# A change to a kernel

A Trainium2 kernel in raw Bass. Each change is traced through the code before it is run; then its result is given, and at the end why.

## The inputs

From the reference program:

~~~python
D_MODEL = 1024
BATCH = 1
SEQ = 256
DEPTH = 2
N_EVEN = (DEPTH + 1) // 2
N_ODD = DEPTH // 2
DN_ALPHA = (2.0 * DEPTH) ** 0.25
DN_BETA = (8.0 * DEPTH) ** -0.25
LN_EPS = 1e-5
NEG = -1e30
Q_BLOCK = 128
GM_WIDTH = D_MODEL // 2
GM_GROUPS = 4
GM_GROUP_DIM = GM_WIDTH // GM_GROUPS
GM_CHUNK = 128
MLA_HEADS = 8
MLA_NOPE = 64
MLA_ROPE = 32
MLA_V = 64
MLA_Q_RANK = D_MODEL // 4
MLA_KV_RANK = D_MODEL // 8
ROPE_BASE = 10000.0
AB_IN = 2 * GM_WIDTH + MLA_Q_RANK + MLA_KV_RANK + MLA_ROPE
AB_MIX = GM_WIDTH + MLA_HEADS * MLA_V
AB_SPLITS = (GM_WIDTH, 2 * GM_WIDTH, 2 * GM_WIDTH + MLA_Q_RANK,
             2 * GM_WIDTH + MLA_Q_RANK + MLA_KV_RANK)
NSA_HEADS = 16
NSA_GROUPS = 2
NSA_HPG = NSA_HEADS // NSA_GROUPS
NSA_DH = 64
NSA_CMP_LEN = 32
NSA_CMP_STRIDE = 16
NSA_CMP_HIDDEN = 256
NSA_SEL_LEN = 64
NSA_TOPK = 8
NSA_SEL_QBLOCK = 64
NSA_WINDOW = 512
NSA_BRANCHES = 3
NSA_KV = NSA_GROUPS * NSA_DH
C_MIX = NSA_HEADS * NSA_DH
NSA_FORCE = 1e4
MOE_GROUPS = 4
def setup_inputs(seed=0):
    out = dict(first_inputs(seed))
    for name, value in second_inputs(seed + 1).items():
        if name != "x":
            out[name + "_2"] = value
    return out
def setup_inputs(seed=0):
    import zlib
    import numpy as np
    out = dict(_drawn_inputs(seed))
    spreads = {}
    factors = {'ab_gm_ln_b': 7.038,
     'ab_mla_q_norm': 5.566,
     'ab_mla_kv_norm': 3.625,
     'c_cmp_pos': 3.972,
     'c_gate_b': 5.108,
     'moe_b_rg': 5.027,
     'moe_b_re': 5.488,
     'norm_mix_2': 7.652,
     'norm_ffn_2': 3.483,
     'attn_q_norm_2': 8.0,
     'attn_k_norm_2': 8.0,
     'moe_b_rg_2': 7.678,
     'moe_b_re_2': 6.547,
     'final_norm_2': 2.834}
    for name, (base, spread) in spreads.items():
        noise = np.random.default_rng([zlib.crc32(name.encode()), seed]).standard_normal(out[name].shape)
        drawn = base * np.exp(spread * noise) if base else spread * noise
        out[name] = __import__('jax').numpy.asarray(drawn.astype(out[name].dtype))
    for name, factor in factors.items():
        out[name] = (out[name] * factor).astype(out[name].dtype)
    return out
~~~

## The kernel

This version passes the check below. Parts that the changes do not touch are left out, as marked.

~~~python
from contextlib import ExitStack
import numpy as np
import concourse.bass as bass
from concourse import mybir
F32 = mybir.dt.float32
I32 = mybir.dt.int32
ALU = mybir.AluOpType
ACT = mybir.ActivationFunctionType
AX = mybir.AxisListType
P = 128
D = 1024
TOK = 256
TT = TOK // P
KC = D // P
NEG = -1e30
RING = 6
DEEP = 9
SLOT = 4096
FILL = 32
NG, EPG = 4, 8
NE = NG * EPG
CAP = 32
SIDE = P // CAP
ROUNDS = NE // SIDE
MAXPASS = TOK // CAP
START = 1
# ... lines 27 to 30 left out
FN1, FN2 = D // 4, D // 2
ALPHA = (2.0 * 2) ** 0.25
LN_EPS, RMS_EPS = 1e-5, 1e-6
CONSTS = 9
class Phase:
    def __init__(self, kind, layer, fn=0):
        self.kind, self.layer, self.fn = kind, layer, fn
        self.slot0 = 0
        self.moe = 0
        self.xt = 0
        self.h = 0
        self.ln = 0
# ... lines 43 to 47 left out
def run_parts(fn, i):
    if fn == FN1:
# ... lines 50 to 55 stand in the diff
def ring_places(plan):
    places = []
    last = {}
    uses = [0] * DEEP
    for ph in plan:
        if ph.kind == "moe":
            own = sorted(range(RING), key=lambda i: last.get(i, -1))
            lent = list(range(RING, DEEP))
            order = own[:4] + lent + own[4:] if ph.fn == FN1 else own[:4] + lent[:2] + own[4:] + lent[2:]
            for i in lent:
# ... lines 66 to 73 stand in the diff
    return places
def moe_slots(fn):
    return (2 * D * fn * SIDE + fn * D * SIDE) // (P * SLOT)
def build_model(nc, a, out, plan):
    at = ring_places(plan)
    with ExitStack() as ctx:
        def sb(name, shape, dt=F32):
            return ctx.enter_context(nc.sbuf_tensor(name, shape, dt))
        def sem(name):
            return ctx.enter_context(nc.semaphore(name))
        ring = sb("ring", [P, RING, SLOT])
        X = sb("X", [P, TT, D])
        XT = sb("XT", [P, KC, TOK])
        HM = sb("HM", [P, TT, D])
        gain = sb("gain", [P, D])
        shift = sb("shift", [P, D])
        mod = sb("mod", [P, 6 * D])
        mod_rows = sb("mod_rows", [P, 512])
        select = sb("select", [P, 16])
        early_rows = sb("early", [P, D])
# ... lines 94 to 96 left out
        work = sb("work", [P, 11248])
        wr = sb("wr", [P, KC, 4 + NE])
        br = sb("br", [4 + NE, 1])
        ident = sb("ident", [P, P])
        ones = sb("ones", [P, P])
        zeros = sb("zeros", [P, P])
        before = sb("before", [P, P])
# ... lines 104 to 107 left out
        stat = sb("stat", [P, 64])
# ... lines 109 to 111 left out
        acc = ctx.enter_context(nc.psum_tensor("acc", [P, TT, D], F32))
        pa = ctx.enter_context(nc.psum_tensor("pa", [P, 2, 512], F32))
        pb = ctx.enter_context(nc.psum_tensor("pb", [P, 2, 512], F32))
# ... lines 115 to 118 left out
        freed = sem("slot_freed")
        h_ready = sem("h_ready")
        xt_ps = sem("xt_ps")
        xt_ready = sem("xt_ready")
        vec = sem("vec_step")
        eps_added = sem("eps_added")
        squared = sem("squared")
        x_ready = sem("x_ready")
        poo = sem("pool_step")
        ln_loaded = sem("ln_loaded")
        ln_used = sem("ln_used")
        var_ready = sem("var_ready")
        rstd_ready = sem("rstd_ready")
        mix_done = sem("mix_done")
        small = sem("small_loaded")
        result_ready = sem("result_ready")
        out_done = sem("out_done")
        phase_done = sem("phase_done")
        S = {}
# ... lines 138 to 148 left out
        def slot(q):
            i = at[q].slot
            return ring[:, i, :] if i < RING else lent[i - RING]
# ... lines 152 to 160 left out
        def bc(v, shape):
            return v.to_broadcast(shape)
# ... lines 163 to 165 left out
            def take(self, *shape, rows=P):
                n = 1
                for s in shape:
                    n *= s
                v = self.t[0:rows, self.at:self.at + n]
                self.at += n
                assert self.at <= self.t.shape[1], (self.at, self.t.shape)
                if len(shape) == 1:
                    return v
                names = " ".join(f"d{i}" for i in range(len(shape)))
                return v.rearrange(f"p ({names}) -> p {names}", **{f"d{i}": s for i, s in enumerate(shape) if i})
# ... lines 177 to 180 left out
        def by_chunk(v):
            return v[:, :, :].rearrange("p a (k c) -> p (a k) c", c=P)
        def input_wait(eng, ph, t=TT - 1):
# ... lines 184 to 188 left out
        def transpose_tensor(pe, src, ph=None):
            for t in range(TT):
                if ph:
                    input_wait(pe, ph, t)
                dst = by_chunk((pa, pb)[t])
                for k in range(KC):
                    last = nc.tensor.transpose(dst[:, k, :], src[:, t, k * P:(k + 1) * P], ident[:, :])
                last.then_inc(xt_ps, 1)
        def transpose_scalar(act, n, dst):
            act.wait_ge(xt_ps, 2 * n + 1)
            nc.scalar.copy(dst[:, :, 0:P], by_chunk(pa)).then_inc(xt_ready, 1)
        def transpose_vector(dve, n, dst):
            dve.wait_ge(xt_ps, 2 * n + 2)
            nc.vector.tensor_copy(dst[:, :, P:TOK], by_chunk(pb)).then_inc(xt_ready, 1)
        def gain_pool(pool, n, g, b=None):
# ... lines 204 to 209 left out
            pool.dma_start(shift[:, :], b.partition_broadcast(P)).then_inc(ln_loaded, 16)
        class Tally:
            def __init__(self):
                self.n = 0
            def next(self):
                self.n += 1
                return self.n
        served, awaited, squares = Tally(), Tally(), Tally()
        def pow_pool(pool, cols, eps=None):
            n = served.next()
            pool.wait_ge(var_ready, n)
            x = stat[:, cols]
            if eps is not None:
                nc.gpsimd.tensor_scalar(x, x, eps, None, ALU.add).then_inc(eps_added, 1)
                pool.wait_ge(eps_added, n)
# ... lines 225 to 234 stand in the diff
        def ln_vector(dve, ph, link, mixed=False):
            dve.wait_ge(ln_loaded, 32 * (ph.ln + 1))
# ... lines 237 to 254 left out
        def mod_of(i):
            return mod[:, i * D:(i + 1) * D]
        def square_scalar(act, x, col, to=junk, ready=var_ready):
            nc.scalar.activation(to, x, ACT.Square, scale=float(D) ** -0.5, accum_out=stat[:, col:col + 1]).then_inc(squared, 1)
            act.wait_ge(squared, squares.next())
            act.sem_inc(ready, 1)
        def squares_scalar(act, first, to=junk):
            for t in range(TT):
                act.wait_ge(x_ready, first + t + 1)
                square_scalar(act, X[:, t, :], 32 + t, to)
        def scale_vector(dve, ln, link, which):
# ... lines 266 to 274 stand in the diff
                to = by_partition(to, FN2)
                halves = [(x[:, h], s[:, h], m[:, h], to[:, h]) for h in range(FN2 // FN1)]
# ... lines 277 to 283 left out
            dve.wait_ge(h_ready, h)
        def gated_vector(dve, link, which, t, n):
            link(nc.vector.tensor_tensor(HM[:, t, :], acc[:, t, :], mod_of(which)[:, :], ALU.mult))
            nc.vector.tensor_tensor(X[:, t, :], X[:, t, :], HM[:, t, :], ALU.add).then_inc(x_ready, 1)
# ... lines 288 to 294 stand in the diff
                gated_vector(dve, link, 2, t, ph.x0 + t + 1)
                modulate_vector(dve, link, 3, t, TT * (nxt.h - 1) + t + 1)
        area = Area(work)
# ... lines 298 to 314 left out
        R = [{n: sem(f"{n}{k}") for n in (
            "p_ready", "pw_ready", "rank_next", "gathered", "xg_copied", "pwt_ps", "pwt_copied", "silu_done", "hh_ready", "ht_ps", "ht_copied", "y_copied", "added")} for k in ("", "_x")]
# ... lines 317 to 437 left out
        def round_sync(sp, ph, g, wait_free, fills, slot_of, inc):
            gate, up, down = moe_names(ph)
# ... lines 440 to 442 left out
            rows = SLOT // (2 * SIDE * ph.fn)
            for i in range(n):
                dst = slot_of(i)
                wait_free(i)
                if i < n - n_down:
                    for m, w in enumerate((gate, up)):
# ... lines 449 to 451 left out
                        sp.dma_start(dst[:, m * SLOT // 2:(m + 1) * SLOT // 2].rearrange("p (j f) -> p j f", j=SIDE), src).then_inc(fills(i), inc)
                else:
                    for m in range(2):
# ... lines 455 to 461 stand in the diff
                    for k in range(KC):
                        for j in range(SIDE):
                            if k == 0 and j % 2 == 0:
                                wait_full(2 * m + j // 2)
                            at = j % 2 * RUN + k * fn
# ... lines 467 to 472 stand in the diff
                    s0 = 4 * half + 2 * m
                    for q in range(KC // 2):
                        k = half * KC // 2 + q
                        for j in range(SIDE):
                            if q == 0 and j % 2 == 0:
                                wait_full(s0 + j // 2)
                            at = j % 2 * RUN + q * fn
                            last = nc.tensor.matmul(hbank[m][j * CAP:(j + 1) * CAP, :], m_xg[:, k, j * CAP:(j + 1) * CAP],
                                                    slot_of(s0 + j // 2)[:, at:at + fn], start=(k == 0), stop=(k == KC - 1))
                    last.then_inc(free[0], 2 * free[1])
        def whole_down_tensor(pe, ph, wait_full, free, slot_of):
            n_down = ph.fn // P
            n_up = moe_slots(ph.fn) - n_down
            for c in range(n_down):
                for h in range(2):
                    for j in range(SIDE):
# ... lines 489 to 492 left out
                        last = nc.tensor.matmul(pa[j * CAP:(j + 1) * CAP, h, :], m_ht[:, c, j * CAP:(j + 1) * CAP],
# ... lines 494 to 500 stand in the diff
            n_up = moe_slots(fn) - n_down
            xg_ps = pa[:, :, :].rearrange("p a (k c) -> p (a k) c", c=P)
            hbank = (pb[:, 0, 0:fn], pb[:, 1, 0:fn])
            pe.wait_ge(r["p_ready"], t + 1 + START)
# ... lines 505 to 516 left out
            pe.wait_ge(r["pwt_copied"], t + 1 + START)
# ... lines 518 to 524 stand in the diff
                for q in range(rows):
                    k = c * rows + q
# ... lines 527 to 531 left out
            pe.wait_ge(r["hh_ready"], t + 1 + START)
            for c in range(n_down):
                hh = m_hh[:, c // 2 * FN1:(c // 2 + 1) * FN1].rearrange("p (f c) -> p f c", c=2)[:, :, c % 2]
                last = nc.tensor.transpose(pb[:, 0, c * P:(c + 1) * P], hh, ident[:, :])
# ... lines 536 to 541 stand in the diff
                held = slot_of(n_up + c).rearrange("p (j f) -> p j f", j=SIDE)
# ... lines 543 to 546 left out
                last.then_inc(*free)
            pe.wait_ge(r["y_copied"], 2 * (t + 1) + START)
            for tt in range(TT):
                for h in range(2):
# ... lines 551 to 565 stand in the diff
            shape = [P, TT, SIDE, CAP]
            dve.wait_ge(r["rank_next"], t + START)
            dve.wait_ge(r["gathered"], t + START)
            one = m_p.rearrange("p t (j s) -> p t j s", j=SIDE)
            gated = m_pw.rearrange("p t (j s) -> p t j s", j=SIDE)
            v.tensor_tensor(one, bc(iota[:, :].unsqueeze(1).unsqueeze(1), shape),
                            bc(m_rank[:, :, ex].unsqueeze(3), shape), ALU.is_equal).then_inc(r["p_ready"], 1)
            dve.wait_ge(r["p_ready"], t + 1 + START)
            dve.wait_ge(r["pwt_ps"], t + START)
            v.tensor_tensor(gated, one, bc(m_w[:, :, ex].unsqueeze(3), shape), ALU.mult).then_inc(r["pw_ready"], 1)
            v.tensor_scalar(m_rank[:, :, ex], m_rank[:, :, ex], float(CAP), None, ALU.subtract).then_inc(r["rank_next"], 1)
            dve.wait_ge(r["gathered"], t + 1 + START)
# ... lines 578 to 583 stand in the diff
            dve.wait_ge(r["ht_ps"], t + 1 + START)
            v.tensor_copy(m_ht[:, 0:fn // P, :], pb[:, 0, 0:fn].rearrange("p (c s) -> p c s", s=P)).then_inc(r["ht_copied"], 1)
            freed_all(dve)
            v.tensor_copy(m_yg[:, 4:8, :], pa[:, 1, :].rearrange("p (k c) -> p k c", c=P)).then_inc(r["y_copied"], 1)
# ... lines 588 to 605 left out
        def moe_tensor(pe, ph):
            n = moe_slots(ph.fn)
            router_tensor(pe, ph)
# ... lines 609 to 615 stand in the diff
            unit = UNITS // n
            with pe.If(more > 0):
                pe.wait_ge(R[0]["y_copied"], 2 * ROUNDS * (ph.moe + 1) + START)
# ... lines 619 to 624 left out
        def moe_other(eng, ph, body, last=False):
            n = moe_slots(ph.fn)
            up = n - ph.fn // P
# ... lines 628 to 670 left out
        MODC = 6 * D // 512
        CTXC = 2 * D // 512
# ... lines 673 to 684 stand in the diff
            done = 0
            for l in range(layer + 1):
                for m in range(n % 2, MODC if l < layer else n + 1, 2):
                    done += 32 if l == 0 and m < CTXC else 16
            return done
# ... lines 690 to 693 left out
        def w_mod_sync(sp, ph, layer):
            w = a["w_mod_2"][layer]
            for n in range(MODC):
                q = ph.slot_mod + n
                dst = slot(q).rearrange("p (k c) -> p k c", k=KC)
# ... lines 699 to 705 left out
        def between(block, ph, layer, early):
            def step(eng, i):
                n = early + i // 2
                if i % 2 and n < MODC:
                    block(eng, ph, layer, n, early)
            return step
# ... lines 712 to 729 left out
        def rows_pool(pool, layer, early):
# ... lines 731 to 733 left out
            for n in range(MODC):
                pool.wait_ge(part_copied, MODC * layer + n + 1)
                part = d_part(n, early)
# ... lines 737 to 780 stand in the diff
            for i in range(n):
                dst = slot(q0 + i)[:, 0:kk * width].rearrange("p (k c) -> p k c", k=kk)
# ... lines 783 to 785 left out
        area = Area(work)
        area.at = 6144
# ... lines 788 to 883 left out
                        v.tensor_tensor(sums, sums, sp["gate"](j), ALU.mult).then_inc(s_gated, 1)
# ... lines 885 to 891 left out
        def out_tensor(pe, ph, q0):
# ... lines 893 to 905 left out
            last.then_inc(freed, 1)
            pe.wait_ge(freed, q0 + 2)
            pe.sem_inc(mix_done, 1)
# ... lines 909 to 920 stand in the diff
        g_rope = rope[:, :].rearrange("p (t s a e) -> p t s a e", t=TT, s=2, a=2)
# ... lines 922 to 927 stand in the diff
        q_ready, qt_ps, qt_copied = sem("queries_ready"), sem("queries_t_ps"), sem("queries_t_copied")
# ... lines 929 to 947 left out
        TURN_AT = {5: 0, 6: 1}
        def second_heads(h):
            return acc[:, 0, 512:D].rearrange("p (k c) -> p k c", c=P), g_q[:, 4 * h:4 * h + 4, P:TOK]
        def gqa_sync(sp, ph):
            stream_sync(sp, a["attn_w_qkv_2"][0], ph.slot0, 4, 2, D + 2 * NKV * HD)
            w_mod_sync(sp, ph, 1)
            stream_sync(sp, a["attn_w_o_2"][0], ph.slot_mod + MODC, 2, 4, D)
        def gqa_pool(pool, ph):
            tile_pows(pool, RMS_EPS)
            pow_pool(pool, slice(32, 48))
            for t in range(TT):
                pow_pool(pool, slice(16 * t, 16 * t + 16))
            rows_pool(pool, 1, None)
            next_router_pool(pool, ph)
# ... lines 962 to 982 stand in the diff
                for h in range(2):
                    last = nc.tensor.matmul(acc[:, 1, h * 512:(h + 1) * 512], XT[:, k, 0:P], w_of(k)[:, h * 512:(h + 1) * 512],
# ... lines 985 to 1019 left out
                    last.then_inc(qt_ps, 1)
# ... lines 1021 to 1028 stand in the diff
            nc.scalar.copy(HM[:, 0, :], acc[:, 1, :]).then_inc(q_copied, 1)
            act.wait_ge(kt_ps, 1)
            nc.scalar.copy(g_kt[:, 0:2, :], pa[:, :, :]).then_inc(kt_copied, 1)
# ... lines 1032 to 1037 left out
            def extra(act, i):
                if i in BLOCK_AT:
                    block_scalar(act, ph, 1, BLOCK_AT[i], None)
                if i in TURN_AT:
                    turned, to = second_heads(TURN_AT[i])
                    act.wait_ge(qt_ps, 2 + TURN_AT[i])
                    nc.scalar.mul(to, turned, HD ** -0.5).then_inc(qt_copied, 1)
            att_scalar(act, ph, gqa_spec(extra))
# ... lines 1046 to 1074 stand in the diff
            link(v.tensor_reduce(stat[:, 32:48], sq, AX.X, ALU.add))
            v.tensor_scalar(stat[:, 32:48], stat[:, 32:48], 1.0 / HD, RMS_EPS, ALU.mult, ALU.add).then_inc(var_ready, 1)
# ... lines 1077 to 1128 left out
        area = Area(work)
# ... lines 1130 to 1133 left out
        f_copied = [sem(f"dft_copied{i}") for i in range(2)]
        def fourier_sync(sp, ph):
# ... lines 1136 to 1143 stand in the diff
                    pool.wait_ge(rows_moved[n % 2], rows_count(1, n))
                pool.dma_start(early_rows[:, :].rearrange("p (t n) -> p t n", t=TT), a["dft"].rearrange("(t p) n -> p t n", p=P)).then_inc(f_loaded, 16)
                gain_pool(pool, plan[ph.i + 2].ln, a["norm_mix_2"][1])
        def context_pow(pool):
            pool.wait_ge(cx_var, TT)
            cx = stat[:, 34:34 + TT]
            nc.gpsimd.tensor_scalar(cx, cx, RMS_EPS, None, ALU.add).then_inc(cx_rstd, 1)
            pool.wait_ge(cx_rstd, 1)
            nc.gpsimd.tensor_tensor(cx, cx, half[:, 0:TT], ALU.pow).then_inc(cx_rstd, 1)
# ... lines 1153 to 1155 left out
        def fourier_tensor(pe, ph):
# ... lines 1157 to 1172 left out
                                                f_a[:, 2 * g + i, s * TOK:(s + 1) * TOK], start=(i + s == 0), stop=(i + s == 2))
# ... lines 1174 to 1179 stand in the diff
                nc.scalar.copy(f_a[:, c, 0:TOK], ps[:, 0:TOK])
                nc.scalar.mul(f_a[:, c, TOK:], ps[:, TOK:], -1.0).then_inc(f_copied[1], 1)
            act.wait_ge(f_done, 1)
# ... lines 1183 to 1190 stand in the diff
                dve.wait_ge(f_ps, c + 1)
# ... lines 1192 to 1210 left out
        area = Area(work)
# ... lines 1212 to 1215 left out
        area.at = 8720
# ... lines 1217 to 1232 left out
        area = Area(work)
        area.at = 6144
# ... lines 1235 to 1456 left out
        SH, SG, SD = 16, 2, 64
        CL, CS = 32, 16
        NB = TOK // CS - CL // CS + 1
# ... lines 1460 to 1469 left out
        area = Area(work)
# ... lines 1471 to 1559 left out
            def w_of(k):
                return slot(ph.slot0 + 2 + k // 2)[:, 0:2 * C_IN].rearrange("p (k c) -> p k c", k=2)[:, k % 2, :]
# ... lines 1562 to 1753 left out
        def _(pool):
            tables_pool(pool, Link(pool, poo))
            for ph in plan:
                if ph.kind == "moe":
# ... lines 1758 to 1761 left out
                    else:
# ... lines 1763 to 1770 stand in the diff
                gain_pool(pool, last_ph.ln + 1, a["final_norm_2"])
                tile_pows(pool, RMS_EPS)
        @block.tensor
        def _(pe):
            pe.sem_inc(xfreed, CREDIT)
            for r in R:
                for s in r.values():
                    pe.sem_inc(s, START)
            for ph in plan:
# ... lines 1780 to 1787 stand in the diff
                if ph.kind == "moe":
# ... lines 1789 to 1792 left out
                    transpose_scalar(act, ph.xt, XT)
# ... lines 1794 to 1802 stand in the diff
        def _(dve):
# ... lines 1804 to 1807 left out
            for ph in plan:
# ... lines 1809 to 1820 stand in the diff
                    dict(ab=ab_vector, nsa=nsa_vector, gqa=gqa_vector, fourier=fourier_vector)[ph.kind](dve, ph, link)
                dve.sem_inc(phase_done, 1)
                if ph.i + 1 < len(plan) and ph.fn == FN1 and plan[ph.i + 1].kind == "mod":
                    dve.sem_inc(x_ready, TT)
            if final:
                dve.wait_ge(ln_loaded, 32 * (last_ph.ln + 2))
                for t in range(TT):
                    rstd_wait(dve)
                    nc.vector.scalar_tensor_tensor(X[:, t, :], X[:, t, :], stat[:, 32 + t:33 + t], gain[:, :], ALU.mult, ALU.mult).then_inc(result_ready, 1)
# ... lines 1830 to 1836 stand in the diff
        block1 = kind in ("ab", "nsa") or fn == FN1
        if not block1 and kind != "mod":
            h += 1
        ph.narrow = sum(q.fn == FN1 for q in plan)
# ... lines 1841 to 1854 stand in the diff
        ln += kind not in ("mod", "gqa")
        ph.lnh = h
        h += block1
        ph.mix = mix
# ... lines 1859 to 1861 left out
        ph.x0 = x
# ... lines 1863 to 1910 left out
~~~

## The check

Each version is built for the chip and then run in the instruction-level simulator with its race detector on. The run must end, and the outputs must be finite and agree with the reference within bounds. A version can fail by a data race, a semaphore race, a deadlock, NaN or inf, wrong values, a read of memory that it has not written, or a refusal by the build. The simulator fills memory that was never written with NaN and refuses most reads of bytes that still belong to an earlier tile. The race detector takes semaphore waits and drains, with what follows from them, as order. Queue order serves between TensorE's matmuls and transposes, except in the row-tile case below; on another engine it does not order a compute instruction's write after an earlier compute instruction's read, whatever the distance. It also counts as data races, when nothing orders them, two engines on one PSUM bank and 32-partition quadrant, reads included; two matmuls from different row tiles of one tiling mode into one bank and quadrant; and two Pool instructions in which different Q7 cores both read or both write the same 16 partitions, the cores being counted from each operand's start partition. A wait on an engine's compute instruction covers its earlier compute instructions. Most reads of SBUF or PSUM bytes last written under another tensor's name are refused, padding included.

## Change 1, to the kernel above

~~~diff
--- before.py
+++ after.py
@@ -50,6 +50,12 @@
         return [(i // 2, 2 * (i % 2), 0), (i // 2, 2 * (i % 2) + 1, 0)]
     half, w, pair = (i // 4, i // 2 % 2, i % 2) if i < 8 else ((i - 8) // 2, 2, i % 2)
     return [(w, 2 * pair, half), (w, 2 * pair + 1, half)]
+RETIRED = {1: (6, 7, 8), 2: (8,)}
+MOD_ROWS = {1: {0: (12, 13), 1: (14, 15), **{g: (2 * g - 4, 2 * g - 3) for g in range(2, 8)}},
+            2: {g: (2 * g - 2, 2 * g - 1) for g in range(1, 6)}, 3: {0: (10, 11)}}
+ROWS_BY = {"gqa": 16, "fourier": 26}
+def rows_before(moe, g):
+    return sum(len(ns) for m in MOD_ROWS for h, ns in MOD_ROWS[m].items() if (m, h) < (moe, g))
 class Place:
     def __init__(self, slot, use, after):
         self.slot, self.use, self.after = slot, use, after
@@ -66,8 +72,9 @@
                 last.pop(i, None)
         else:
             order = sorted(range(RING), key=lambda i: last.get(i, -1))
+        rest = [i for i in order if i not in RETIRED.get(ph.moe, ())] if ph.kind == "moe" else order
         for n in range(ph.slots()):
-            i = order[n % len(order)]
+            i = order[n] if n < len(order) else rest[(n - len(order)) % len(rest)]
             uses[i] += 1
             places.append(Place(i, uses[i], last.get(i)))
             last[i] = len(places) - 1
@@ -225,10 +232,8 @@
             else:
                 pool.sem_inc(eps_added, 1)
             nc.gpsimd.tensor_tensor(x, x, half[:, 0:cols.stop - cols.start], ALU.pow).then_inc(rstd_ready, 1)
-        def tile_pows(pool, eps, between=None):
-            for t in range(TT):
-                if t and between:
-                    between(pool)
+        def tile_pows(pool, eps):
+            for t in range(TT):
                 pow_pool(pool, slice(32 + t, 33 + t), eps)
         def rstd_wait(dve):
             dve.wait_ge(rstd_ready, awaited.next())
@@ -266,9 +271,14 @@
             dve.wait_ge(ln_loaded, 32 * (ln + 1))
             link(nc.vector.scalar_tensor_tensor(shift[:, :], mod_of(which + 1), 1.0, gain[:, :], ALU.add, ALU.mult))
             dve.sem_inc(ln_used, 1)
+        def scaled_vector(dve, ln, link, n):
+            dve.wait_ge(row_copied, n)
+            dve.wait_ge(ln_loaded, 32 * (ln + 1))
+            link(nc.vector.scalar_tensor_tensor(mod_of(1), mod_of(1), 1.0, gain[:, :], ALU.add, ALU.mult))
+            dve.sem_inc(ln_used, 1)
         def modulate_vector(dve, link, which, t, h):
             v = nc.vector
-            x, s, m, to = X[:, t, :], shift[:, :], mod_of(which), HM[:, t, :]
+            x, s, m, to = X[:, t, :], shift[:, :] if which == 3 else mod_of(1), mod_of(which), HM[:, t, :]
             halves = [(x, s, m, to)]
             if which == 3:
                 x, s, m = (z.rearrange("p (h f r) -> p h f r", h=FN2 // FN1, f=P) for z in (x, s, m))
@@ -288,7 +298,7 @@
             dve.wait_ge(x_ready, n)
         def mixed_vector(dve, ph, link):
             nxt = plan[ph.i + 1]
-            dve.wait_ge(row_copied, ph.rows0)
+            dve.wait_ge(row_copied, ROWS_BY[ph.kind])
             scale_vector(dve, nxt.ln, link, 3)
             for t in range(TT):
                 dve.wait_ge(mix_done, TT * ph.mix + t + 1)
@@ -455,7 +465,7 @@
                         c = i - (n - n_down)
                         src = down[bass.ds(g * SIDE + m * 2, 2)].rearrange("j (h p c) f -> h c p j f", p=P, c=2)[c // 2, c % 2]
                         sp.dma_start(dst[:, m * SLOT // 2:(m + 1) * SLOT // 2].rearrange("p (j f) -> p j f", j=2), src).then_inc(fills(i), inc)
-        def whole_up_tensor(pe, ph, wait_full, free, slot_of, hbank):
+        def whole_up_tensor(pe, ph, g, wait_full, free, slot_of, hbank):
             fn = ph.fn
             if fn == FN1:
                 for m in range(2):
@@ -467,6 +477,8 @@
                             last = nc.tensor.matmul(hbank[m][j * CAP:(j + 1) * CAP, :], m_xg[:, k, j * CAP:(j + 1) * CAP],
                                                     slot_of(2 * m + j // 2)[:, at:at + fn], start=(k == 0), stop=(k == KC - 1))
                     last.then_inc(free[0], 2 * free[1])
+                    if m == 0:
+                        context_tensor(pe, ph, g)
                 return
             for half in range(2):
                 for m in range(2):
@@ -494,7 +506,7 @@
                                                 slot_of(i)[:, at:at + 512], start=(c == 0), stop=(c == n_down - 1))
                 if c % 2:
                     last.then_inc(free[0], 2 * free[1])
-        def round_tensor(pe, ph, r, t, wait_full, free, slot_of, whole=False):
+        def round_tensor(pe, ph, r, t, wait_full, free, slot_of, whole=False, g=None):
             fn = ph.fn
             rows = SLOT // (2 * SIDE * fn)
             n_down = fn // P
@@ -518,7 +530,8 @@
             pe.wait_ge(r["ht_copied"], t + START)
             pe.wait_ge(r["xg_copied"], 2 * (t + 1) + START)
             if whole:
-                whole_up_tensor(pe, ph, wait_full, free, slot_of, hbank)
+                rows_tensor(pe, ph, g)
+                whole_up_tensor(pe, ph, g, wait_full, free, slot_of, hbank)
             for c in range(0 if whole else n_up):
                 wait_full(c)
                 held = slot_of(c).rearrange("p (m j r f) -> p m j r f", m=2, j=SIDE, r=rows)
@@ -536,6 +549,8 @@
             last.then_inc(r["ht_ps"], 1)
             pe.wait_ge(r["ht_copied"], t + 1 + START)
             if whole:
+                rows_done(pe, ph, g)
+                context_done(pe, ph, g)
                 whole_down_tensor(pe, ph, wait_full, free, slot_of)
             for c in range(0 if whole else n_down):
                 wait_full(n_up + c)
@@ -551,15 +566,19 @@
                     last = nc.tensor.matmul(acc[:, tt, h * 512:(h + 1) * 512], m_pwt[:, tt * P:(tt + 1) * P],
                                             m_yg[:, 4 * h:4 * h + 4, :], start=False, stop=True, skip_group_check=True)
             last.then_inc(r["added"], 1)
-        def round_scalar(act, ph, r, t, freed_gate, freed_all):
+        def round_scalar(act, ph, r, t, g, freed_gate, freed_all):
             fn = ph.fn
             act.wait_ge(r["gathered"], t + 1 + START)
             nc.scalar.copy(m_xg[:, 0:4, :], pa[:, 0, :].rearrange("p (k c) -> p k c", c=P)).then_inc(r["xg_copied"], 1)
+            if r is R[0]:
+                rows_scalar(act, ph, g)
             freed_gate(act)
             nc.scalar.activation(m_silu[:, 0:fn], pb[:, 0, 0:fn], ACT.Silu).then_inc(r["silu_done"], 1)
+            if r is R[0]:
+                context_scalar(act, ph, g)
             freed_all(act)
             nc.scalar.copy(m_yg[:, 0:4, :], pa[:, 0, :].rearrange("p (k c) -> p k c", c=P)).then_inc(r["y_copied"], 1)
-        def round_vector(dve, ph, r, t, g, freed_up, freed_all):
+        def round_vector(dve, ph, link, r, t, g, freed_up, freed_all):
             fn = ph.fn
             v = nc.vector
             ex = bass.ds(g * SIDE, SIDE)
@@ -578,6 +597,8 @@
             v.tensor_copy(m_xg[:, 4:8, :], pa[:, 1, :].rearrange("p (k c) -> p k c", c=P)).then_inc(r["xg_copied"], 1)
             dve.wait_ge(r["pwt_ps"], t + 1 + START)
             v.tensor_copy(m_pwt, pb[:, 1, 0:TOK]).then_inc(r["pwt_copied"], 1)
+            if r is R[0]:
+                rows_vector(dve, ph, link, g)
             dve.wait_ge(r["silu_done"], t + 1 + START)
             freed_up(dve)
             v.tensor_tensor(m_hh[:, 0:fn], m_silu[:, 0:fn], pb[:, 1, 0:fn], ALU.mult).then_inc(r["hh_ready"], 1)
@@ -609,7 +630,7 @@
             for g in range(ROUNDS):
                 q = ph.slot0 + g * n
                 round_tensor(pe, ph, R[0], g + ROUNDS * ph.moe, lambda i: slot_wait(pe, q + i), (freed, 1),
-                             lambda i: slot(q + i), whole=True)
+                             lambda i: slot(q + i), whole=True, g=g)
             pe.wait_ge(extra_ready, ph.moe + 1)
             more = pe.value_load(extra_i[0:1, ph.moe, 0:1], min_val=0, max_val=MAXPASS - 1)
             base = pe.value_load(extra_i[0:1, ph.moe, 1:2], min_val=0, max_val=4 * (MAXPASS - 1))
@@ -673,12 +694,10 @@
         area = Area(work)
         area.at = 8208
         d_cond = area.take(KC, CAP)
-        d_sel = work[:, 6144:6144 + (MODC + CTXC) * P].rearrange("p (n c) -> p n c", c=P)
-        c_mod = work[:, 9200:9200 + 2 * D]
+        c_mod = mod[:, 4 * D:6 * D]
         d_bank = acc[:, 0, 512:D]
         cond_ready, cond_silu = sem("cond_ready"), sem("cond_silu")
-        part_copied, row_ps, row_copied, sel_ready = sem("part_copied"), sem("row_ps"), sem("row_copied"), sem("selectors_ready")
-        work_free = sem("work_free")
+        part_copied, row_ps, row_copied = sem("part_copied"), sem("row_ps"), sem("row_copied")
         bias_loaded = sem("bias_loaded")
         rows_moved = [sem(f"rows_moved{i}") for i in range(2)]
         def rows_count(layer, n):
@@ -737,44 +756,73 @@
                 pool.dma_start(mod_rows[4 * n:4 * n + 4, :], part[0:P:CAP, :]).then_inc(rows_moved[n % 2], 16)
                 if layer == 0 and n < CTXC:
                     pool.dma_start(mod_rows[48 + 4 * n:52 + 4 * n, :], part[1:P:CAP, :]).then_inc(rows_moved[n % 2], 16)
-        N_SHIFT_SCALE = 4
-        def mod_blocks(ph):
-            return [*range(N_SHIFT_SCALE), *(range(MODC, MODC + CTXC) if ph.layer == 0 else ()), *range(N_SHIFT_SCALE, MODC)]
-        def mod_bank(i):
-            return (pa, pb)[i // 2 % 2][:, i % 2, :]
-        def mod_tensor(pe, ph):
-            pe.wait_ge(bias_loaded, 16 * (ph.layer + 1))
-            for n in (MODC - 2, MODC - 1):
-                pe.wait_ge(rows_moved[n % 2], rows_count(ph.layer, n))
-            blocks = mod_blocks(ph)
+        flat_xt = XT[:, 0:4, :].rearrange("p k c -> p (k c)")
+        def rows_tensor(pe, ph, g):
+            blocks = MOD_ROWS.get(ph.moe, {}).get(g, ())
+            if blocks:
+                layer = int(ph.moe > 1)
+                pe.wait_ge(bias_loaded, 16 * (layer + 1))
+                for n in (MODC - 2, MODC - 1):
+                    pe.wait_ge(rows_moved[n % 2], rows_count(layer, n))
             for i, n in enumerate(blocks):
-                if i == 0 or i == N_SHIFT_SCALE:
-                    pe.wait_ge(sel_ready, 2 * ph.layer + 1 + (i > 0))
-                if i >= 4:
-                    pe.wait_ge(row_copied, ph.rows0 + i - 3)
-                nc.tensor.matmul(mod_bank(i), d_sel[:, n, :], mod_rows[:, :], start=True, stop=True).then_inc(row_ps, 1)
-            pe.wait_ge(row_copied, ph.rows0 + len(blocks))
-        flat_xt = XT[:, 0:4, :].rearrange("p k c -> p (k c)")
-        ctx_in = mod[:, 4 * D:6 * D].rearrange("p (t d) -> p t d", t=TT)
-        def mod_scalar(act, ph):
-            act.wait_ge(work_free, ph.layer + 1)
-            for lo, hi in ((0, N_SHIFT_SCALE), (N_SHIFT_SCALE, MODC + CTXC)):
-                nc.scalar.copy(d_sel[:, lo:hi, :], bc(select[:, lo:hi].unsqueeze(2), [P, hi - lo, P])).then_inc(sel_ready, 1)
-            if ph.layer == 0:
+                nc.tensor.matmul(pa[:, i, :], bc(select[:, n:n + 1], [P, P]), mod_rows[:, :], start=True, stop=True).then_inc(row_ps, 1)
+        def rows_done(pe, ph, g):
+            if g in MOD_ROWS.get(ph.moe, {}):
+                pe.wait_ge(row_copied, rows_before(ph.moe, g) + 2)
+        def rows_scalar(act, ph, g):
+            blocks = MOD_ROWS.get(ph.moe, {}).get(g, ())
+            if (ph.moe, g) == (1, 2):
+                act.wait_ge(freed, ph.slot0 + 7)
+            if (ph.moe, g) == (1, 6):
+                act.wait_ge(cx_ready, 1)
+            if (ph.moe, g) == (2, 1):
+                act.wait_ge(freed, ph.slot0 + DEEP)
+            for i, n in enumerate(blocks):
+                act.wait_ge(row_ps, rows_before(ph.moe, g) + i + 1)
+                dst = mod[:, n * 512:(n + 1) * 512] if n < MODC else c_mod[:, (n - MODC) * 512:(n - MODC + 1) * 512]
+                nc.scalar.copy(dst, pa[:, i, :]).then_inc(row_copied, 1)
+            if (ph.moe, g) == (1, 2):
                 act.wait_ge(cx_loaded, 16)
                 for t in range(TT):
-                    square_scalar(act, ctx_in[:, t, :], 34 + t, flat_xt, cx_var)
+                    square_scalar(act, g_cx[:, t, :], 34 + t, work[:, 9200:9200 + D], cx_var)
+            if (ph.moe, g) == (1, 3):
                 act.wait_ge(cx_rstd, 2)
                 for t in range(TT):
-                    nc.scalar.mul(g_cx[:, t, :], ctx_in[:, t, :], stat[:, 34 + t:35 + t]).then_inc(cx_normed, 1)
-            for i, n in enumerate(mod_blocks(ph)):
-                if ph.layer == 1 and i == N_SHIFT_SCALE:
-                    squares_scalar(act, ph.x0 - TT, flat_xt)
-                act.wait_ge(row_ps, ph.rows0 + i + 1)
-                dst = mod[:, n * 512:(n + 1) * 512] if n < MODC else c_mod[:, (n - MODC) * 512:(n - MODC + 1) * 512]
-                nc.scalar.copy(dst, mod_bank(i)).then_inc(row_copied, 1)
-            if ph.layer == 0:
-                squares_scalar(act, ph.x0 - TT, flat_xt)
+                    nc.scalar.mul(g_cx[:, t, :], g_cx[:, t, :], stat[:, 34 + t:35 + t]).then_inc(cx_normed, 1)
+        def rows_vector(dve, ph, link, g):
+            v = nc.vector
+            if (ph.moe, g) == (1, 2):
+                dve.wait_ge(small, ph.small)
+                dve.wait_ge(row_copied, 4)
+                link(v.scalar_tensor_tensor(c_mod[:, D:], c_mod[:, D:], 1.0, early_rows[:, :], ALU.add, ALU.mult))
+            if (ph.moe, g) == (1, 4):
+                dve.wait_ge(row_copied, 8)
+                link(v.scalar_tensor_tensor(mod_of(1), mod_of(1), 1.0, early_rows[:, :], ALU.add, ALU.mult))
+            if ph.moe == 1 and g in (4, 5):
+                t = g - 4
+                dve.wait_ge(cx_normed, TT)
+                link(v.tensor_tensor(g_cx[:, t, :], g_cx[:, t, :], c_mod[:, D:], ALU.mult))
+                link(v.tensor_tensor(g_cx[:, t, :], g_cx[:, t, :], c_mod[:, 0:D], ALU.add))
+                if t == TT - 1:
+                    dve.sem_inc(cx_ready, 1)
+            if (ph.moe, g) == (2, 3):
+                scaled_vector(dve, plan[ph.i + 2].ln, link, rows_before(2, 3))
+        def context_tensor(pe, ph, g):
+            if ph.moe == 1 and g >= ROUNDS - TT:
+                t = g - (ROUNDS - TT)
+                pe.wait_ge(cx_ready, 1)
+                rows_done(pe, ph, g)
+                for k in range(KC):
+                    last = nc.tensor.transpose(by_chunk(pa)[:, k, :], g_cx[:, t, k * P:(k + 1) * P], ident[:, :])
+                last.then_inc(cx_ps, 1)
+        def context_done(pe, ph, g):
+            if ph.moe == 1 and g >= ROUNDS - TT:
+                pe.wait_ge(cx_copied, g - (ROUNDS - TT) + 1)
+        def context_scalar(act, ph, g):
+            if ph.moe == 1 and g >= ROUNDS - TT:
+                t = g - (ROUNDS - TT)
+                act.wait_ge(cx_ps, t + 1)
+                nc.scalar.copy(g_hct[:, :, t * P:(t + 1) * P], by_chunk(pa)).then_inc(cx_copied, 1)
         def weights_of(w, cols, kk, i):
             return w[i * kk * P:(i + 1) * kk * P, cols].rearrange("(k p) c -> p k c", p=P)
         def stream_sync(sp, w, q0, n, kk, width):
@@ -909,12 +957,12 @@
         NH, HD, NKV = 16, 64, 4
         NKEY = 2 * TOK
         area = Area(work)
-        g_cx = area.take(TT, D)
-        g_k = work[:, 0:2048].rearrange("p (t j u e) -> p t j u e", t=4, j=NKV, u=2)
+        g_k = area.take(4, NKV, 2, HD)
+        g_v = area.take(4, NKV * HD)
         g_hct = area.take(KC, TOK)
         g_q = g_hct
-        g_v = area.take(4, NKV * HD)
         g_tmp = area.take(D)
+        g_cx = area.take(TT, D)
         area.at = 8480
         g_root = area.take(48)
         g_turn = area.take(TT, 2, 2, 2, HD // 2)
@@ -922,6 +970,7 @@
         g_kt = work[:, 9200:11248].rearrange("p (j t) -> p j t", j=NKV)
         cx_loaded, cx_var, cx_rstd, cx_normed = sem("context_loaded"), sem("context_squares"), sem("context_rstd"), sem("context_normed")
         cx_ready, q_copied = sem("context_ready"), sem("q_copied")
+        cx_ps, cx_copied, cx_kv = sem("context_t_ps"), sem("context_t_copied"), sem("context_keys_copied")
         g_sq = [shift[:, :], t_e[:, 0, :]]
         kv_done, q_done, q_squared = sem("keys_values_done"), sem("queries_done"), sem("queries_squared")
         k_ready, kt_ps, kt_copied = sem("keys_ready"), sem("keys_t_ps"), sem("keys_t_copied")
@@ -962,21 +1011,20 @@
         def gqa_tensor(pe, ph):
             def w_of(k):
                 return slot(ph.slot0 + k // 2)[:, 0:3072].rearrange("p (k c) -> p k c", k=2)[:, k % 2, :]
-            transpose_tensor(pe, HM, ph)
-            pe.wait_ge(xt_ready, 2 * (ph.xt + 1))
+            pe.wait_ge(R[0]["y_copied"], 2 * ROUNDS * 2 + START)
             for k in range(KC):
                 if k % 2 == 0:
                     slot_wait(pe, ph.slot0 + k // 2)
                 for t in range(TT):
-                    last = nc.tensor.matmul(acc[:, 0, t * 512:(t + 1) * 512], XT[:, k, t * P:(t + 1) * P], w_of(k)[:, D:D + 512],
+                    last = nc.tensor.matmul(pa[:, t, :], g_hct[:, k, t * P:(t + 1) * P], w_of(k)[:, D:D + 512],
                                             start=(k == 0), stop=(k == KC - 1))
             last.then_inc(kv_done, 1)
-            pe.wait_ge(cx_ready, 1)
-            transpose_tensor(pe, g_cx)
-            pe.wait_ge(xt_ready, 2 * (ph.xt + 2))
+            pe.wait_ge(cx_kv, 2 * TT)
+            transpose_tensor(pe, HM, ph)
+            pe.wait_ge(xt_ready, 2 * (ph.xt + 1))
             for k in range(KC):
                 for t in range(TT):
-                    last = nc.tensor.matmul(pa[:, t, :], g_hct[:, k, t * P:(t + 1) * P], w_of(k)[:, D:D + 512],
+                    last = nc.tensor.matmul(acc[:, 0, t * 512:(t + 1) * 512], XT[:, k, t * P:(t + 1) * P], w_of(k)[:, D:D + 512],
                                             start=(k == 0), stop=(k == KC - 1))
             last.then_inc(kv_done, 1)
             for k in range(KC):
@@ -1021,8 +1069,15 @@
             att_tensor(pe, ph, gqa_spec(extra))
             out_tensor(pe, ph, ph.slot_mod + MODC)
         def gqa_scalar(act, ph):
+            moe = plan[ph.i - 2]
+            for t in range(TT):
+                act.wait_ge(h_ready, TT * moe.lnh + t + 1)
+                square_scalar(act, X[:, t, :], 32 + t, flat_xt)
+            act.wait_ge(kv_done, 1)
+            for t in range(TT):
+                nc.scalar.copy(g_k[:, 2 + t, :, 0, :], pa[:, t, 0:256].rearrange("p (j e) -> p j e", j=NKV)).then_inc(cx_kv, 1)
+                nc.scalar.copy(g_v[:, 2 + t, :], pa[:, t, 256:512]).then_inc(cx_kv, 1)
             transpose_scalar(act, ph.xt, XT)
-            transpose_scalar(act, ph.xt + 1, g_hct)
             cond_scalar(act, ph, 1)
             act.wait_ge(q_done, 1)
             nc.scalar.activation(g_sq[0], acc[:, 1, :], ACT.Square).then_inc(q_squared, 1)
@@ -1046,29 +1101,20 @@
         def gqa_vector(dve, ph, link):
             v = nc.vector
             cond_vector(dve, 1)
-            dve.wait_ge(small, ph.small)
-            dve.wait_ge(row_copied, ph.rows0 - MODC + N_SHIFT_SCALE)
-            link(v.scalar_tensor_tensor(shift[:, :], mod_of(1), 1.0, early_rows[:, :], ALU.add, ALU.mult))
-            link(v.scalar_tensor_tensor(c_mod[:, D:], c_mod[:, D:], 1.0, early_rows[:, :], ALU.add, ALU.mult))
             for t in range(TT):
                 modulate_vector(dve, link, 0, t, TT * (ph.h - 1) + t + 1)
             transpose_vector(dve, ph.xt, XT)
-            dve.wait_ge(cx_normed, TT)
-            for t in range(TT):
-                link(v.tensor_tensor(g_cx[:, t, :], g_cx[:, t, :], c_mod[:, D:], ALU.mult))
-                link(v.tensor_tensor(g_cx[:, t, :], g_cx[:, t, :], c_mod[:, 0:D], ALU.add))
-            dve.sem_inc(cx_ready, 1)
-            transpose_vector(dve, ph.xt + 1, g_hct)
             for w in range(2):
                 for c in range(2):
                     for u in range(2):
                         g = hgain[:, w, :].rearrange("p (a u e) -> p a u e", a=2, u=2)[:, :, u, :]
                         link(v.tensor_tensor(g_turn[:, :, w, c, u, :].rearrange("p t (a e) -> p t a e", a=2), g_rope[:, :, c, :, :],
                                              bc(g.unsqueeze(1), [P, TT, 2, 16]), ALU.mult))
-            for i, bank in enumerate((acc[:, 0, :].rearrange("p (t c) -> p t c", t=TT), pa)):
-                dve.wait_ge(kv_done, i + 1)
-                link(v.tensor_copy(g_k[:, 2 * i:2 * i + 2, :, 0, :], bank[:, :, 0:256].rearrange("p t (j e) -> p t j e", j=NKV)))
-                link(v.tensor_copy(g_v[:, 2 * i:2 * i + 2, :], bank[:, :, 256:512]))
+            own = acc[:, 0, :].rearrange("p (t c) -> p t c", t=TT)
+            dve.wait_ge(kv_done, 2)
+            link(v.tensor_copy(g_k[:, 0:2, :, 0, :], own[:, :, 0:256].rearrange("p t (j e) -> p t j e", j=NKV)))
+            link(v.tensor_copy(g_v[:, 0:2, :], own[:, :, 256:512]))
+            dve.wait_ge(cx_kv, 2 * TT)
             keys = work[:, 0:2048].rearrange("p (n u e) -> p n u e", u=2, e=HD)[:, :, 0, :]
             sq = g_tmp.rearrange("p (h e) -> p h e", e=HD)
             link(v.tensor_tensor(sq, keys, keys, ALU.mult))
@@ -1136,8 +1182,8 @@
             stream_sync(sp, a["fourier_w_o_2"][0], ph.slot0, 2, 4, D)
         def ahead_pool(pool, ph):
             if plan[ph.i + 1].layer == 0:
-                pool.wait_ge(phase_done, ph.i)
-                pool.dma_start(ctx_in, a["ctx_2"][0].rearrange("(t p) d -> p t d", p=P)).then_inc(cx_loaded, 16)
+                pool.wait_ge(freed, ph.slot0 + 6)
+                pool.dma_start(g_cx, a["ctx_2"][0].rearrange("(t p) d -> p t d", p=P)).then_inc(cx_loaded, 16)
             else:
                 pool.wait_ge(cx_ready, 1)
                 for n in (MODC - 2, MODC - 1):
@@ -1174,6 +1220,7 @@
             last.then_inc(f_done, 1)
             out_tensor(pe, ph, ph.slot0)
         def fourier_scalar(act, ph):
+            squares_scalar(act, ph.x0 - TT, flat_xt)
             for c in range(1, KC, 2):
                 act.wait_ge(f_ps, c + 1)
                 ps = (pa, pb)[c // 2 % 2][:, c % 2, :]
@@ -1183,8 +1230,6 @@
             nc.scalar.copy(XT[:, 0:4, :], acc[:, 0, :].rearrange("p (k c) -> p k c", c=TOK)).then_inc(s_out, 1)
         def fourier_vector(dve, ph, link):
             v = nc.vector
-            dve.wait_ge(row_copied, ph.rows0 - MODC + N_SHIFT_SCALE)
-            scale_vector(dve, ph.ln, link, 0)
             for t in range(TT):
                 modulate_vector(dve, link, 0, t, TT * (ph.h - 1) + t + 1)
             for c in range(0, KC, 2):
@@ -1763,8 +1808,9 @@
                         gain_pool(pool, ph.ln, a["norm_ffn_2"][ph.layer])
                     if ph.i + 1 < len(plan) and plan[ph.i + 1].kind == "mod":
                         ahead_pool(pool, ph)
-                    before_gqa = ph.fn == FN1 and ph.i + 1 < len(plan) and plan[ph.i + 1].kind == "mod"
-                    tile_pows(pool, None if ph.fn == FN1 else RMS_EPS, context_pow if before_gqa else None)
+                    if ph.moe == 1:
+                        context_pow(pool)
+                    tile_pows(pool, None if ph.fn == FN1 else RMS_EPS)
                 elif ph.kind != "mod":
                     dict(ab=ab_pool, nsa=nsa_pool, gqa=gqa_pool, fourier=fourier_pool)[ph.kind](pool, ph)
             if final:
@@ -1780,8 +1826,8 @@
                 if ph.kind == "moe":
                     transpose_tensor(pe, source(ph), ph)
                     moe_tensor(pe, ph)
-                else:
-                    dict(ab=ab_tensor, nsa=nsa_tensor, mod=mod_tensor, gqa=gqa_tensor, fourier=fourier_tensor)[ph.kind](pe, ph)
+                elif ph.kind != "mod":
+                    dict(ab=ab_tensor, nsa=nsa_tensor, gqa=gqa_tensor, fourier=fourier_tensor)[ph.kind](pe, ph)
         @block.scalar
         def _(act):
             for ph in plan:
@@ -1794,9 +1840,9 @@
                     if ph.fn == FN1:
                         by_run_scalar(act, ph, 1)
                     router_scalar(act, ph)
-                    moe_other(act, ph, lambda r, t, g, gate, up, every: round_scalar(act, ph, r, t, gate, every))
-                else:
-                    dict(ab=ab_scalar, nsa=nsa_scalar, mod=mod_scalar, gqa=gqa_scalar, fourier=fourier_scalar)[ph.kind](act, ph)
+                    moe_other(act, ph, lambda r, t, g, gate, up, every: round_scalar(act, ph, r, t, g, gate, every))
+                elif ph.kind != "mod":
+                    dict(ab=ab_scalar, nsa=nsa_scalar, gqa=gqa_scalar, fourier=fourier_scalar)[ph.kind](act, ph)
             if final:
                 squares_scalar(act, last_ph.x0)
         @block.vector
@@ -1809,12 +1855,11 @@
                 if ph.kind == "moe":
                     transpose_vector(dve, ph.xt, XT)
                     router_vector(dve, ph, link)
-                    moe_other(dve, ph, lambda r, t, g, gate, up, every: round_vector(dve, ph, r, t, g, up, every), last=True)
-                    if ph.i + 1 < len(plan) and plan[ph.i + 1].kind == "mod":
-                        dve.sem_inc(work_free, 1)
+                    moe_other(dve, ph, lambda r, t, g, gate, up, every: round_vector(dve, ph, link, r, t, g, up, every), last=True)
                     if ph.fn == FN1:
                         ln_vector(dve, ph, link)
                     else:
+                        dve.wait_ge(row_copied, rows_before(ph.moe + (ph.moe == 3), 0))
                         for t in range(TT):
                             gated_vector(dve, link, 5, t, ph.x0 + t + 1)
                 elif ph.kind != "mod":
@@ -1830,7 +1875,7 @@
 def make_plan(kinds):
     plan = []
     slot = 0
-    moe = xt = h = ln = small = att = out_ = masked = rows = mix = x = 0
+    moe = xt = h = ln = small = att = out_ = masked = mix = x = 0
     for i, (kind, layer, fn) in enumerate(kinds):
         ph = Phase(kind, layer, fn)
         ph.i = i
@@ -1841,14 +1886,12 @@
         ph.slot0, ph.moe, ph.xt, ph.h, ph.ln, ph.att0, ph.out0, ph.masked0 = slot, moe, xt, h, ln, att, out_, masked
         ph.natt = {"ab": 4, "nsa": 16, "gqa": 16}.get(kind, 0)
         ph.slot_mod = slot + {"nsa": 6, "gqa": 4}.get(kind, 0)
-        ph.rows0 = rows
-        rows += {0: 16, 1: 12}[layer] if kind == "mod" else 0
         ph.nout = {"ab": 5, "nsa": 8, "gqa": 8, "fourier": 2}.get(kind, 0)
         small += 16 * {"ab": 0, "nsa": 9, "moe": 0, "gqa": 0, "fourier": 0, "mod": 0}[kind]
         ph.small = small
         slot += ph.slots()
         moe += kind == "moe"
-        xt += {"mod": 0, "fourier": 0, "gqa": 2}.get(kind, 1)
+        xt += {"mod": 0, "fourier": 0, "gqa": 1}.get(kind, 1)
         att += ph.natt
         out_ += ph.nout
         masked += ph.natt if kind in ("ab", "nsa") else 0
~~~

### Trace

1. Hunks in order.
 - RETIRED, MOD_ROWS, ROWS_BY and `rows_before` are new tables. `ring_places` wraps over `rest`, which skips retired lent slots.
 - `tile_pows` loses `between`. `scaled_vector` scales `mod_of(1)` in place, and `modulate_vector` reads it for which 0.
 - `mixed_vector` waits on `ROWS_BY`.
 - The MoE round gains `rows_tensor`, `rows_scalar`, `rows_vector` and `context_*` (bank pair pa, `row_ps`, `row_copied`, `cx_*`).
 - `d_sel`, `sel_ready` and `work_free` go; `c_mod` moves to mod columns 4096 to 6143; the mod phase's bodies go.
 - The gqa layout is reordered, and the context's keys and values come first, through pa and `cx_kv`. The fourier phase starts with the squares. `ahead_pool` and `context_pow` move. `rows0` goes and gqa's xt falls to 1.

2. Row counts. MOD_ROWS[1] has groups 0 to 7, two blocks each: 16. MOD_ROWS[2] has groups 1 to 5: 10. MOD_ROWS[3] has group 0: 2. Total 28, the old 16+12. `rows_before(2,3)` = 16+4 = 20, covering layer 1 blocks 0 to 3, so shift and scale are there before `scaled_vector`. ROWS_BY gqa 16 and fourier 26 match. In the vector's moe branch, moe 3 waits `rows_before(4,0)` = 28; moe 1 (if FN2) would wait 0+... `rows_before(1,0)` = 0. Which moe has which width? The plan's tail is moe 1 (FN1), mod, gqa, moe 2, mod, fourier, moe 3. Moe 2 must be the phase before the second mod; `plan[ph.i + 1].kind == "mod"` with `ph.fn == FN1` fits 1. For moe 2 of width FN2, `rows_before(2,0)` = 16, which covers block-0 gate rows 10 and 11.

3. Layer 0 block order: group 0 gives 12, 13 and group 1 gives 14, 15; these are context rows. Group 2 gives 0, 1; group 3 gives 2, 3; group 7 gives 10, 11. Block 12 lands in `c_mod[:, 0:512]`, mod column 4096; 8..11 later overwrite the same columns, at groups 6 and 7. `act.wait_ge(cx_ready, 1)` at (1,6) stands before those copies, and `cx_ready` follows the vector's last `c_mod` use at group 5. Closed.

4. Does moe 1's own epilogue read mod? `ln_vector` is for FN1, with gain and shift; a following mixed modulation uses `mod_of(0)` in gqa. Those rows are copied by group 3, ordered by waits in `rows_vector` at (1,4), `row_copied >= 8`: 4 context, then blocks 0 to 3. Closed.

5. Does moe 2's last layer use `mod_of(5)` (blocks 10, 11 of layer 0) while layer-1 rows arrive? Moe 2 writes blocks 0 to 9 at groups 1 to 5; 10 and 11 wait for moe 3. Moe 2's `gated_vector(dve, link, 5, ...)` reads 10, 11 of layer 0 after its rounds; fourier's start reads them no more. Blocks 6 to 9 are `mod_of(3)` and `mod_of(4)`, used by `mixed_vector` before moe 2 begins. Its ordering to ACT's writes runs through `row_ps`, PE and the round's vector steps. Closed.

6. `mod_rows` must hold layer 1's rows in moe 2: `rows_moved` waits on PE cover the last even and odd counts. Layer 0's rows, moved before moe 1, are read by group 7's matmuls; layer 1's moves in `rows_pool(pool, 1, None)` come in gqa, gated by `part_copied` from blocks run in gqa on PE, after those matmuls. Fourier's early part goes through `ahead_pool`, with `cx_ready`. In moe 1 the layer-1 early parts could arrive? The `else` arm belongs to moe 2, `plan[ph.i + 1].layer` 1, and the code waits only for counts there. Closed.

7. The matmul operand: `bc(select[:, n:n + 1], [P, P])` as stationary, a step-0 free dimension. The Trainium skill's access rule is that dim 0 carries the partitions and every later dim is an element step; a step of 0 is encodable. It says FWL allows a column step from -1023 to 1024. Legal. select has 16 columns, n up to 15.

8. PSUM pa in a whole FN1 round. Gathered x goes to pa; ACT copies pa half 0 and the vector half 1 to `m_xg`; PE waits `xg_copied` 2*(t+1) and then `rows_tensor` writes pa banks 0 and 1. ACT copies both. PE's `rows_done` precedes the down matmuls into pa. In groups 6 and 7 `context_tensor` calls `rows_done` first and transposes into pa; `context_done` precedes the down part. For pa the previous writer is thus always retired. Is ACT's later access beside the vector's? The vector next reads pa after `freed_all`. Closed.

9. Deadlock between ACT and PE in a round. PE order: rows, gate up, context transposes, up, transposes of hh, `rows_done`, `context_done`, down. ACT order: xg copy, rows copies, `freed_gate`, Silu, context copy. Context transposes wait `row_copied` (ACT already past) and `cx_ready`. In FN1 the gate's matmul increments `freed` by 2 before `context_tensor`, so Silu does not wait for it. Closed. For `(1, 2)` ACT waits `freed >= slot0 + 7`: the rounds have moe_slots(256) = (2·1024·256·4 + 256·1024·4)/524288 = 6 slots. `freed` after group 1 is slot0+12, met.

10. `(1,2)` then waits `cx_loaded`: Pool's load waits `freed >= slot0 + 6`, after group 0. It sits in `ahead_pool`, run in the moe branch of Pool after the router. g_cx's bytes: g_k 2048, g_v 1024, g_hct 2048, g_tmp 1024, so g_cx is 6144 to 8191. Which tensors there? The lent slots: RETIRED {6,7,8} for moe 1. Lent slots 6 and 7 lie in work, whose printed form is left out; `order = own[:4] + lent + own[4:]` puts 6, 7, 8 at places 4, 5, 6 of the phase. Freed of 7 places is what ACT waits on before writing work 9200. Lent slot 6 is place 4 and 7 is place 5; freed 6 covers both, 8 being place 6. So the load is written after slots 6 and 7 are free, if 8 lies elsewhere (9200 region partly, or a different tensor). g_cx [6144, 8192) within lent slots 6 and 7; scratch at 9200 waits one more. This is consistent with the waits chosen.

11. After retirement no place of moe 1 past the 9th uses 6, 7 or 8: `order` length 9, `rest` six. n = 9 onwards takes rest. Wait ordering of slot reuse uses `last`, updated. For moe 2, FN2: order `own[:4] + lent[:2] + own[4:] + lent[2:]`, 8 is the ninth place, retired after freed slot0 + DEEP; ACT at (2,1) waits that. moe_slots(512) = 12, so group 0 frees slot0+12; met. What is written in moe 2 by ACT at that point? mod only; the wait protects a mod region or similar. So lent slot 8 may lie in mod. Then in moe 1 slot 8 in mod would clash with `c_mod` writes at group 0!

12. Is that so? In moe 1, group 0 copies blocks 12, 13 to mod columns 4096 to 5119, and group 1 copies 14, 15 to 5120 to 6143, with no `freed` wait; the wait comes at (1,2), before mod columns 0 to 1023. Slot 8 as mod[:, 0:4096] fits every wait: free after place 7 in moe 1, after place 9 in moe 2, and c_mod above 4096 escapes it. This supports the layout without proving it; the lent table's line is left out.

13. Correction to step 11's worry: under that layout the c_mod columns are never lent, so groups 0 and 1 need no slot wait. They do need old readers of mod columns 4096 up to be finished; none is printed between nsa and moe 1. The exact bytes of `m_*` in work are left out, so overlap with 9200 or 3072 cannot be formed here.

14. Context chain. ACT at (1,2) squares tile 0 and 1 into 9200, each with a `squared` wait between, raising `cx_var` to 2. Pool's `context_pow` adds eps, waits, powers, `cx_rstd` 2. ACT at (1,3) scales g_cx in place, `cx_normed` 2. The vector at (1,4), (1,5) applies scale and shift through link, then `cx_ready`. Does Pool reach `context_pow`? Its earlier waits are `freed` and the gain load; `tile_pows` for the layer norm comes after. No cycle.

15. Gqa start. PE waits `R[0]["y_copied"]` = 2·8·2 + START = 33, moe 1's last round, then writes pa; the conditional extra rounds have their own PE waits on `y_copied` before the last matmuls. g_hct: last `context_done` waits `cx_copied` 2. ACT copies pa to g_k tiles 2, 3 and g_v after `kv_done` 1; PE waits `cx_kv` 4 before transposing into pa. The own half goes to acc bank pair 0 and `kv_done` 2; the vector waits that and `cx_kv` 4 before reading all keys. ACT's squares wait `h_ready`, run before; PE needs HM, which needs those squares and the vector, neither of which needs PE's later work. No cycle.

16. flat_xt as scratch: ACT writes XT[:, 0:4] in gqa, and the vector's XT half follows `xt_ps`, after PE's `h_ready`, after the rstd of these squares. In fourier, squares wait `x_ready`, after moe 2's rounds. Ordered. xt count: gqa now does one transpose and waits `2 * (ph.xt + 1)`, agreeing with xt 1.

17. `scaled_vector` at (2,3) needs fourier's gain: Pool's else arm loads it after `cx_ready` and `rows_moved`, both met before moe 2's group 1. early_rows' last vector read is at (1,4), before `cx_ready`, so the dft load is ordered. shift still holds moe 2's scale untouched. Group 5's blocks 8 and 9 make 26, matched by fourier's wait.

18. Weighing: no fault follows from printed lines. The riskiest accesses are the context load into work 6144 to 8191 during moe 1, closed by `pool.wait_ge(freed, ph.slot0 + 6)` with RETIRED, and the c_mod overwrite, closed by `act.wait_ge(cx_ready, 1)`. The remaining doubt is the unseen scratch layout in work. The forecast is a pass.

Verdict before the run: it passes the check (chance of passing: 70 in 100).

### Result

The version failed with a data race.

~~~text
RaceCondition: Single-core race (core 0)
WRITE(stat) without proper synchronization with prior op WRITE(stat) which is Pool instruction #86, but this WRITE is only synchronized with Pool instructions through #85.
Prior Instruction I-1472 :  PL TensorTensor out=[dt.float32@stat_set+33:[[64, 128], [1, 1]]] in=[dt.float32@stat_set+33:[[64, 128], [1, 1]], dt.float32@half_set:[[64, 128], [1, 1]]] op=AluOpType.pow  update:S[rstd_ready]++1
Current Instruction I-10919 : DVE TensorScalarPtr wait:S[vec_step]>=162 out=[dt.float32@stat_set+33:[[64, 128], [1, 1]]] in=[dt.float32@stat_set+27:[[64, 128], [1, 1]], 0.00001] op0=AluOpType.add reverse0=False op1=AluOpType.bypass reverse1=False apply_transpose=False is_tensor_scalar_addr=False is_scalar_tensor_tensor=False is_tensor_tensor_scan=False negate_second_output=False  update:S[var_ready]++1
~~~

## Trying a fix

The current instruction is the vector engine's write of stat column 33, variance from column 27 plus LN_EPS, which increments var_ready: likely tile 1 in the left-out ln_vector of moe 1. The prior one, Pool #86, is pow_pool's power on the same column; the writer is ordered only through #85. That power should follow this write, but var_ready is one shared count. The new gqa_scalar waits `h_ready` at `TT * moe.lnh + t + 1`, so after tile 0 alone ACT runs square_scalar and increments var_ready. Pool's tile 1 wait is met by it. ACT's increments must come after both layer-norm ones. The count x_ready supplies this, since moe 1 raises it by TT only after ln_vector; the removed mod_scalar waited there. Fourier's squares follow gated_vector, which takes no var_ready, and need no change.

~~~diff
--- before.py
+++ after.py
@@ -1070,8 +1070,5 @@
             out_tensor(pe, ph, ph.slot_mod + MODC)
         def gqa_scalar(act, ph):
-            moe = plan[ph.i - 2]
-            for t in range(TT):
-                act.wait_ge(h_ready, TT * moe.lnh + t + 1)
-                square_scalar(act, X[:, t, :], 32 + t, flat_xt)
+            squares_scalar(act, ph.x0 - TT, flat_xt)
             act.wait_ge(kv_done, 1)
             for t in range(TT):
~~~

ACT now raises var_ready only after moe 1's ln_vector, so Pool's tile 1 power must count the vector's increment. The count should fit: gqa's own gated_vector waits `ph.x0 + t + 1`, so `ph.x0` already includes moe 1's TT. The vector reaches that increment without needing gqa work from ACT, so no cycle appears. What remains is a second fault behind this one, above all in the left-out scratch layout that the moved context load and keys use. Chance of passing: 71 in 100.

The patched version passed the check.

The run confirms that ordering ACT's two increments after the layer norm ends this race, and the check found no second fault; the patched version was not run on a chip. The patch cures the fault and gives up tile 0's squares beside tile 1's layer norm. "ACT's increments must come after both layer-norm ones" holds only while they share a count; `square_scalar` takes another `ready`. Placing the writer in `ln_vector` was a guess at left-out lines, marked likely.

## Why change 1 failed

The rule on counts decides: an increment that a wait did not mean to count, and that could meet it in place of a counted one, is safe only if ordered after the wait or after the increments it counted. ACT's first was ordered after neither. Before the change the wait on `x_ready` ordered it after both.

A run on the chip could give wrong values: the Trainium skill's architecture page has engines in parallel, synchronised only by semaphores, so tile 1 could use a wrong reciprocal root (not run).

The trace in hindsight. Step 15 dismissed the place with "ACT's squares wait `h_ready`, run before", and step 14 followed Pool only as far as "`tile_pows` for the layer norm comes after". Neither asked which engine's increment meets each `var_ready` wait. It was assumed that per-tile order on `h_ready` also orders increments of the shared counter.

The diff showed otherwise: it drops the wait on `x_ready` for one on `h_ready` counted from `moe.lnh`, while `square_scalar` keeps its default `ready=var_ready`, which the vector engine also raises. The patched version takes the first wait back.

Step 18's "no fault follows from printed lines" was therefore said with this question unasked. The row counts of step 2 recount correctly to 28.

To carry over. When a change weakens or moves the wait before an increment, list every increment of that semaphore and every wait on it. For each wait for at least a count, an increment that it does not mean to count, and that could meet it in place of a counted one, must be ordered after the wait or after the increments that it does count.
